# A change to a kernel

A Trainium2 kernel in raw Bass. Each change is traced through the code before it is run; then its result is given, and at the end why.

## The inputs

From the reference program:

~~~python
D_MODEL = 1024
BATCH = 1
SEQ = 1024
DEPTH = 1
HEAD_DIM = 64
BLOCK = 128
NEG_INF = -1e30
A_HEADS = 8
A_KV_HEADS = 2
A_WINDOW = 128
B_HEADS = 8
B_PATTERNS = ((128, 1), (512, 4), (2048, 16))
C_HEADS = 8
IDX_HEADS = 4
IDX_DIM = 64
TOPK_MAX = 256
D_HEADS = 8
N_BRANCH = 4
BRANCH_WIDTH = 8 * HEAD_DIM
N_ALIBI_HEADS = A_HEADS + B_HEADS + C_HEADS
D_FF = 2816
CONV_WIDTH = 3
LN_EPS = 1e-5
DEEPNORM_ALPHA = (2 * DEPTH) ** 0.25
DEEPNORM_BETA = (8 * DEPTH) ** -0.25
IN_SPLIT_SIZES = (
    A_HEADS * HEAD_DIM, A_KV_HEADS * HEAD_DIM, A_KV_HEADS * HEAD_DIM,
    B_HEADS * HEAD_DIM, B_HEADS * HEAD_DIM, B_HEADS * HEAD_DIM,
    C_HEADS * HEAD_DIM, HEAD_DIM, HEAD_DIM, IDX_HEADS * IDX_DIM, IDX_DIM, IDX_HEADS,
    D_HEADS * HEAD_DIM, D_HEADS * HEAD_DIM, D_HEADS * HEAD_DIM, D_HEADS,
)
IN_WIDTH = sum(IN_SPLIT_SIZES)
kernel_name = "hybrid_gated_parallel_mixer_deepnorm"
_drawn_inputs = setup_inputs
def setup_inputs(seed: int = 0) -> dict:
    key = jax.random.key(seed)
    ks = jax.random.split(key, 17)
    nrm = lambda k, shape, scale: jax.random.normal(k, shape, jnp.float32) * scale
    return {
        "x": nrm(ks[0], (BATCH, SEQ, D_MODEL), 1.0),
        "w_in": nrm(ks[1], (DEPTH, D_MODEL, IN_WIDTH), D_MODEL ** -0.5),
        "b_forget": jnp.linspace(1.0, 6.0, D_HEADS, dtype=jnp.float32)[None] + nrm(ks[2], (DEPTH, D_HEADS), 0.1),
        "sinks": nrm(ks[3], (DEPTH, A_HEADS), 0.5),
        "w_branch": nrm(ks[4], (DEPTH, N_BRANCH, BRANCH_WIDTH, D_MODEL), BRANCH_WIDTH ** -0.5),
        "w_gate": nrm(ks[5], (DEPTH, D_MODEL, N_BRANCH * D_MODEL), D_MODEL ** -0.5),
        "b_gate": nrm(ks[6], (DEPTH, N_BRANCH * D_MODEL), 0.1),
        "w_out": nrm(ks[7], (DEPTH, D_MODEL, D_MODEL), DEEPNORM_BETA * D_MODEL ** -0.5),
        "ln1_g": 1.0 + nrm(ks[8], (DEPTH, D_MODEL), 0.02),
        "ln1_b": nrm(ks[9], (DEPTH, D_MODEL), 0.02),
        "w_up": nrm(ks[10], (DEPTH, D_MODEL, D_FF), D_MODEL ** -0.5),
        "w_ffn_gate": nrm(ks[11], (DEPTH, D_MODEL, D_FF), D_MODEL ** -0.5),
        "conv_w": nrm(ks[12], (DEPTH, CONV_WIDTH, D_FF), CONV_WIDTH ** -0.5),
        "conv_b": nrm(ks[13], (DEPTH, D_FF), 0.02),
        "w_down": nrm(ks[14], (DEPTH, D_FF, D_MODEL), DEEPNORM_BETA * D_FF ** -0.5),
        "ln2_g": 1.0 + nrm(ks[15], (DEPTH, D_MODEL), 0.02),
        "ln2_b": nrm(ks[16], (DEPTH, D_MODEL), 0.02),
    }
def setup_inputs(seed=0):
    import zlib
    import numpy as np
    out = dict(_drawn_inputs(seed))
    spreads = {}
    factors = {'sinks': 6.62,
     'b_gate': 7.101,
     'ln1_g': 2.854,
     'ln1_b': 2.708,
     'conv_b': 8.0,
     'ln2_g': 2.863,
     'ln2_b': 2.858}
    for name, (base, spread) in spreads.items():
        noise = np.random.default_rng([zlib.crc32(name.encode()), seed]).standard_normal(out[name].shape)
        drawn = base * np.exp(spread * noise) if base else spread * noise
        out[name] = jnp.asarray(drawn.astype(out[name].dtype))
    for name, factor in factors.items():
        out[name] = (out[name] * factor).astype(out[name].dtype)
    return out
~~~

## The kernel

This version passes the check below. Parts that the changes do not touch are left out, as marked.

~~~python
import math
from contextlib import ExitStack
import numpy as np
import concourse.bass as bass
from concourse import mybir
F32 = mybir.dt.float32
F32R = mybir.dt.float32r
BF16 = mybir.dt.bfloat16
U32 = mybir.dt.uint32
U8 = mybir.dt.uint8
ALU = mybir.AluOpType
ACT = mybir.ActivationFunctionType
P = 128
D_MODEL = 1024
SEQ = 1024
NTOK = SEQ // P
NKT = D_MODEL // P
HALF = 512
HD = 64
# ... lines 20 to 23 left out
D_FF = 2816
NFF = D_FF // P
NCONV = 3
H_SLOTS = 8
LN_EPS = 1e-5
ALPHA = 2.0 ** 0.25
HUGE = 1e30
A, B, C, D = range(4)
# ... lines 32 to 44 left out
FIRST_TOPK = TOPK // P
SC_OFF = {}
# ... lines 47 to 51 left out
PT_SLOTS = 3
PROB_SLOTS = 3
# ... lines 54 to 66 left out
    def next(self, k=1):
        self.n += k
        return self.n
# ... lines 70 to 92 left out
BANK_OF = [sorted(set(_banks), key=_banks.index).index(g) for g in _banks]
# ... lines 94 to 145 left out
    at = {A: ((3, "q0", 0), (5, "q0", 1), (6, "q1", None)),
          C: ((8, "q0", 0), (14, "q0", 1), (16, "q1", None))}.get(
        br, ((3, "k0", 0), (6, "k0", 1), (10, "q0", 0), (14, "q", 1), (15, "q1", 0), (16, "k1", 0), (17, "k1", 1),
             (18, "v", 0), (21, "v", 1)))
# ... lines 150 to 174 left out
PRODUCTS = ([(0, 1), (1, 1), (0, 2), (1, 2)] + [(n, p) for n in range(2) for p in (6, 5, 7, 3, 4)]
            + [(n, p) for n in range(2, NFF) for p in (1, 6, 2, 5, 7, 3, 4)])
AT = {np_: q for q, np_ in enumerate(PRODUCTS)}
OP_SLOTS = 8
OP_EARLY = 4
OP_AHEAD = 6
# ... lines 181 to 190 stand in the diff
def pieces(n, size=HALF):
    return [(s, min(size, n - s)) for s in range(0, n, size)]
def build_layer(nc, x, w_in, b_forget, sinks, w_branch, w_gate, b_gate, w_out, ln1_g, ln1_b,
                w_up, w_ffn_gate, conv_w, conv_b, w_down, ln2_g, ln2_b, out):
    STEPS = steps()
    ctx = ExitStack()
    def sem(name):
        return ctx.enter_context(nc.semaphore(name))
    def sb(name, shape, dt=F32, scope=ctx):
        return scope.enter_context(nc.sbuf_tensor(name, shape, dt))
    with ctx:
        act_at = -(-nc.sbuf_base // 32) * 32
        act_hi = sb("act_hi", [P, NKT, SEQ], F32R)
        act_lo = sb("act_lo", [P, NKT, SEQ], F32R)
        w_raw = sb("w_raw", [P, 2, 1024])
        mid = sb("mid", [P, NKT, SEQ])
# ... lines 207 to 239 left out
        KB = 1024
        raw_at, wo_at = act_at + 64 * KB, mixer_at
        t23 = nc.alloc_sbuf_tensor_at("t23", [P, 4, 2, 2, HALF], F32R, offset=raw_at)
        gelu_s = nc.alloc_sbuf_tensor_at("gelu_s", [P, 2, SEQ], F32, offset=raw_at + 32 * KB)
        t4 = nc.alloc_sbuf_tensor_at("t4", [P, 2, 4, HALF], F32R, offset=raw_at + 40 * KB)
# ... lines 245 to 251 stand in the diff
        w_sum = nc.alloc_sbuf_tensor_at("w_sum", [P, 4, HALF], F32, offset=wo_at + 24 * KB)
        up_s = nc.alloc_sbuf_tensor_at("up_s", [P, SEQ], F32, offset=wo_at + 32 * KB)
# ... lines 254 to 269 stand in the diff
        chunk = [chunk2[:, 0:HALF], chunk2[:, HALF:1024]]
        obank = [obank2[:, 0:HALF], obank2[:, HALF:1024]]
        c_dram = nc.dram_tensor("c_forget", [HEADS, SEQ], F32, kind="Internal").ap()
# ... lines 273 to 278 stand in the diff
        late_params = sem("late_params")
# ... lines 280 to 289 left out
        turned_free = sem("turned_free")
# ... lines 291 to 294 left out
        t_lo = sem("t_lo")
# ... lines 296 to 299 left out
        op_lo = sem("op_lo")
        product_done = sem("product_done")
        first_taken = sem("first_taken")
        second_taken = sem("second_taken")
        combined = sem("combined")
        conv_set = sem("conv_set")
        conv_done = sem("conv_done")
        gelu_done = sem("gelu_done")
# ... lines 308 to 314 stand in the diff
        down_full = [sem(f"down_full{t}") for t in range(4)]
        down_free = [sem(f"down_free{t}") for t in range(4)]
# ... lines 317 to 340 left out
        split_done = sem("split_done")
# ... lines 342 to 345 left out
        ln_loaded = sem("ln_loaded")
        out_ready = sem("out_ready")
# ... lines 348 to 357 left out
        def stage(br):
            return mid[:, 3, :] if br in (B, D) else staged
        o_hi, o_lo = heads[:, 0:4, :], heads[:, 4:8, :]
# ... lines 361 to 367 stand in the diff
            if br == A:
# ... lines 369 to 384 left out
        def half_cols(h):
            return slice(h * HALF, (h + 1) * HALF)
# ... lines 387 to 395 left out
        def w_tile(src, c0, cols, kt=NKT):
# ... lines 397 to 464 left out
        def operand_source(n, p):
            if p in (1, 2):
                return up_raw[:, n % 2, (p - 1) * HALF:p * HALF]
            return gate_raw[:, n % 2, HALF:SEQ] if p == 4 else w_sum[:, SUM_OF[p], :]
        def product_place(n, p):
# ... lines 470 to 488 stand in the diff
            tiles, halves, splits, probs = (Tally(), Tally()), Tally(), Tally(), Tally()
# ... lines 490 to 694 left out
            for at, step in enumerate(STEPS):
# ... lines 696 to 819 left out
                elif kind == "up":
                    for q, (n, p) in enumerate(PRODUCTS):
# ... lines 822 to 846 left out
                        for k in range(4):
                            cols = tokens_of(k)
                            for m, (w, part) in enumerate(((hi, 0), (hi, 1), (lo, 0))):
                                moving = tokens(p, part, k)
                                dst = place.rearrange("p (j t) -> p j t", t=P) if p in (6, 7) else place
                                last = nc.tensor.matmul(dst, w[:, cols], moving,
                                                        start=(p in (1, 6, 5) and k == 0 and m == 0),
                                                        stop=(k == 3 and m == 2),
# ... lines 855 to 889 stand in the diff
            ring = Tally()
            def load_weights(source):
                dram, kt, cols, _k = source
                g = ring.next() - 1
                if g >= 2:
                    sp.wait_ge(lo_ready, g - 1)
                at = 0
# ... lines 897 to 901 left out
            def load_up(n):
                sp.dma_start(up_raw[:, n % 2, :].rearrange("p (k c) -> p k c", c=P), w_tile(w_up[0], n * P, P)
                             ).then_inc(up_loaded[n % 2], 16)
            def load_gate(n):
# ... lines 906 to 915 stand in the diff
            def store_h(n):
# ... lines 917 to 928 stand in the diff
                sp.dma_start(mid[:, t, :], x[0, t * P:(t + 1) * P, :]).then_inc(x_loaded[t], 16)
            def forget_bias(h):
                if h == 0:
                    sp.wait_ge(c_stored, 16)
                sp.wait_ge(bias_used, h + 1)
                sp.dma_start((bias, dist)[h % 2][:, :], c_dram[h].partition_broadcast(P)
                             ).then_inc(c_bias[h % 2], 16)
            for step in STEPS[3:]:
# ... lines 937 to 957 left out
                if step[0] == "outproj":
                    for row, t in enumerate(ROWS):
                        sp.wait_ge(split_done, O_SPLITS + row + 1)
                        sp.dma_start(mid[:, row, :], x[0, t * P:(t + 1) * P, :]).then_inc(x_loaded[t], 16)
                    for n in range(2):
                        load_up(n)
                    for row, t in enumerate(ROWS):
                        if row == NTOK - 1:
                            sp.wait_ge(*outproj_done[0])
                            for n in range(2):
                                load_gate(n)
# ... lines 969 to 1005 stand in the diff
                sp.wait_ge(out_ready, NTOK + s)
                sp.dma_start(out[0, (NTOK - 1) * P:, half_cols(s)], mid[:, NTOK - 1, half_cols(s)]
                             ).then_inc(out_stored, 16)
            sp.wait_ge(out_stored, 16 * (NTOK + 1))
        @block.scalar
        def _(act):
# ... lines 1012 to 1041 left out
            def part(dst, src, func=ACT.Copy, **kw):
                nc.scalar.activation(dst, src, func, **kw).then_inc(act_part, 1)
# ... lines 1044 to 1057 left out
            def take_first(n):
                act.wait_ge(product_done, AT[n, 1] + 1)
                if n >= 2:
                    act.wait_ge(combined, 5 * (n - 2) + COMBINED[4])
                nc.scalar.activation(first_s[:, n % 2, :], product_place(n, 1), ACT.Copy).then_inc(first_taken, 1)
            def gelu(n):
                act.wait_ge(conv_done, n + 1)
                if n >= 2:
                    act.wait_ge(h_stored[n % 2], 16 * (n // 2))
                elif n == 0:
                    act.wait_ge(t_lo, 16)
                    act.wait_ge(x1_stored[NTOK - 2], 16)
# ... lines 1070 to 1089 stand in the diff
                last = nc.scalar.activation(prob_slot(br, u)[:, 0:n], prob_slot(br, u)[:, 0:n], ACT.Exp,
                                            bias=att_stat(0, u), scale=-1.0, accum_out=att_stat(1, u))
                if u % 2 == 1:
                    if br == A:
                        last = nc.scalar.activation(att_pair(2, u // 2), att_pair(0, u // 2), ACT.Exp,
                                                    bias=sink[:, h:h + 1])
                    last.then_inc(exp_done, 1)
# ... lines 1097 to 1179 left out
            for step in STEPS:
# ... lines 1181 to 1296 left out
                elif kind == "outproj":
# ... lines 1298 to 1303 left out
                    def x1_hi(row):
# ... lines 1305 to 1314 left out
                        else:
                            if j == 0:
                                act.wait_ge(lo_ready, len(ring_list))
                            else:
                                act.wait_ge(t_lo, 4 * j)
# ... lines 1320 to 1325 left out
                    for row in range(NTOK):
                        tiles[(row + 1) % 2].next()
                        if row >= 1:
# ... lines 1329 to 1335 stand in the diff
                    operands(AT[0, 5])
                    x1_hi(NTOK - 1)
                elif kind == "up":
                    for q in range(2, len(PRODUCTS)):
# ... lines 1340 to 1350 left out
                        elif p == 3:
# ... lines 1352 to 1354 left out
                            act.wait_ge(second_taken, n + 1)
                            act.wait_ge(combined, 5 * n + COMBINED[3])
                            if n >= 1:
                                act.wait_ge(h_ready, n)
                            nc.scalar.activation(conv_s[:, :], up_s[:, :], ACT.Identity, scale=convw[:, 2, n:n + 1],
                                                 bias=convb[:, n:n + 1]).then_inc(conv_set, 1)
                        elif p == 4:
                            if n == LAST:
                                split_h(2)
# ... lines 1364 to 1388 stand in the diff
            def own(ins):
                ins.then_inc(pool_step, 1)
                pool.wait_ge(pool_step, own_steps.next())
            def split_weights(n=1):
                for _ in range(n):
# ... lines 1394 to 1396 left out
                    nc.gpsimd.tensor_tensor(split_into(1, g), w_raw[:, g % 2, 0:kt * cols],
                                            split_into(0, g).bitcast(F32),
                                            ALU.subtract).then_inc(lo_ready, 1)
            ops = Tally()
            def operands(last):
                while ops.n <= min(last, len(PRODUCTS) - 1):
                    q = ops.next() - 1
                    pool.wait_ge(op_hi, q + 1)
                    nc.gpsimd.tensor_tensor(operand(q, 1), operand_source(*PRODUCTS[q]), operand(q, 0).bitcast(F32),
                                            ALU.subtract).then_inc(op_lo, 1)
# ... lines 1407 to 1413 stand in the diff
                                        base=0, pattern=[[-1, P]], channel_multiplier=1))
# ... lines 1415 to 1436 left out
            for step in STEPS:
# ... lines 1438 to 1460 left out
                if step[0] == "outproj":
                    for j in range(4):
                        if j == 3:
                            operands(AT[0, 5])
                        for i, p in enumerate((6, 5, 7, 4)):
                            pool.wait_ge(t_hi, 4 * j + i + 1)
                            nc.gpsimd.tensor_tensor(token_block(p, 1, j), t_source(p, 2 * j + 1),
                                                    token_block(p, 0, j).bitcast(F32), ALU.subtract).then_inc(t_lo, 1)
                        if j >= 1:
                            operands(2 * j - 1)
# ... lines 1471 to 1480 stand in the diff
            chunks, obanks, parts, own_steps = Tally(), Tally(), Tally(), Tally()
            tiles, halves, pts, exps_done, keys = (Tally(), Tally()), Tally(), Tally(), Tally(), Tally()
            def own(ins):
                ins.then_inc(vec_step, 1)
                dve.wait_ge(vec_step, own_steps.next())
# ... lines 1486 to 1730 left out
            def v_lo():
                for c in range(2):
                    t = chunk_in().rearrange("p (t h c) -> p t h c", h=2, c=HD)
                    b = slice(4 * c, 4 * c + 4)
                    lo_part(v_view[:, b, :, HD:P], t, v_view[:, b, :, 0:HD]).then_inc(chunk_free, 1)
            def lo_part(dst, src, hi, waits=1):
# ... lines 1737 to 1770 stand in the diff
                    q = summed.next() - 1
                    n, p = PRODUCTS[q]
# ... lines 1773 to 1775 left out
                    a1, a2, b1, b2 = up[:, 0:HALF], up[:, HALF:SEQ], gate[:, 0:HALF], gate[:, HALF:SEQ]
                    s5, s6, s7, s3 = (w_sum[:, k, :] for k in range(4))
                    if n >= 1:
                        dve.wait_ge(op_lo, AT[n - 1, {6: 5}.get(p, p)] + 1)
# ... lines 1780 to 1806 left out
            for step in STEPS:
# ... lines 1808 to 1992 left out
                elif kind == "up":
# ... lines 1994 to 2002 left out
                    for q in range(4, len(PRODUCTS)):
# ... lines 2004 to 2027 left out
                        elif p == 4:
# ... lines 2029 to 2033 left out
                            for back in (1, 2):
                                ins = nc.vector.scalar_tensor_tensor(
                                    conv_s[:, back:SEQ], up_s[:, 0:SEQ - back],
                                    convw[:, NCONV - 1 - back, n:n + 1], conv_s[:, back:SEQ], ALU.mult, ALU.add)
                                if back == 1:
# ... lines 2039 to 2083 stand in the diff
    out = []
    pv, banks = 0, 2
# ... lines 2086 to 2111 left out
~~~

## The check

Each version is built for the chip and then run in the instruction-level simulator with its race detector on. The run must end, and the outputs must be finite and agree with the reference within bounds. A version can fail by a data race, a semaphore race, a deadlock, NaN or inf, wrong values, a read of memory that it has not written, or a refusal by the build. The simulator fills memory that was never written with NaN and refuses most reads of bytes that still belong to an earlier tile.

## Change 1, to the kernel above

~~~diff
--- before.py
+++ after.py
@@ -181,10 +181,20 @@
 SUM_OF = {5: 0, 6: 1, 7: 2, 3: 3}
 COMBINED = {6: 1, 5: 2, 7: 3, 3: 4, 4: 5}
 LAST = NFF - 1
-DN_SLOTS = 6
-DN_AHEAD = 4
-DN_TAIL = 5
-NORMED = [NFF + 5 + 4 * t for t in range(4)]
+KFF = NFF // 2
+DN_PRODUCTS = (6, 1, 7, 2, 4, 5, 3)
+DN_PLACE = {6: 0, 7: 0, 4: 0, 3: 0, 1: 1, 2: 1, 5: 1}
+NDOWN = KFF * len(DN_PRODUCTS)
+DN_ADDED = {6: ((1, 0),), 1: ((0, 1), (1, 0), (1, 1)), 7: ((1, 1),), 2: ((0, 0),), 4: ((0, 1),),
+            5: ((1, 1), (1, 0)), 3: ((1, 0),)}
+DN_FIRST = ((6, (1, 0)), (1, (0, 1)), (1, (1, 1)), (2, (0, 0)))
+NORMED = [5 * KFF + 2 + 3 * t for t in range(4)]
+DN_SUM = {5: 0, 6: 1, 7: 2, 3: 3, 4: 3}
+DN_SLOTS = 12
+DN_RAW = 4
+DN_AHEAD = 8
+DN_TAIL = 6
+ROWS_AT = [12, 14, 16, 18, 3, 5, 7, 9]
 T_MADE = {5: 1, 6: 2, 7: 3, 4: 4}
 ROWS = [t + 4 * u for t in range(4) for u in range(2)]
 OUT_ORDER = [(row, range(s, s + 4)) for s in (0, 4) for row in range(2)] + [(row, range(NKT)) for row in range(2, NTOK)]
@@ -245,7 +255,7 @@
         h_in = nc.alloc_sbuf_tensor_at("h_in", [P, 2, NKT, SEQ], F32, offset=act_at)
         op_early = nc.alloc_sbuf_tensor_at("op_early", [P, OP_EARLY, 2, HALF], F32R, offset=wo_at + 64 * KB)
         up_raw = nc.alloc_sbuf_tensor_at("up_raw", [P, 2, 1024], F32, offset=wo_at + 80 * KB)
-        dn_hi = nc.alloc_sbuf_tensor_at("dn_hi", [P, 2, 1024], F32R, offset=wo_at + 88 * KB)
+        dn_hi = nc.alloc_sbuf_tensor_at("dn_hi", [P, 4, HALF], F32R, offset=wo_at + 88 * KB)
         t_sum = nc.alloc_sbuf_tensor_at("t_sum", [P, 2, HALF], F32, offset=wo_at + 97 * KB)
         op_late = nc.alloc_sbuf_tensor_at("op_late", [P, OP_SLOTS - OP_EARLY, 2, HALF], F32R, offset=wo_at)
         gate_raw = nc.alloc_sbuf_tensor_at("gate_raw", [P, 2, 1024], F32, offset=wo_at + 16 * KB)
@@ -254,16 +264,17 @@
         gate_s = nc.alloc_sbuf_tensor_at("gate_s", [P, SEQ], F32, offset=wo_at + 36 * KB)
         conv_s = nc.alloc_sbuf_tensor_at("conv_s", [P, SEQ], F32, offset=wo_at + 40 * KB)
         first_s = nc.alloc_sbuf_tensor_at("first_s", [P, 2, HALF], F32, offset=wo_at + 44 * KB)
-        dn_raw = nc.alloc_sbuf_tensor_at("dn_raw", [P, 2, 1024], F32, offset=wo_at + 48 * KB)
-        dn_more = nc.alloc_sbuf_tensor_at("dn_more", [P, 2, 2, 1024], F32R, offset=wo_at + 64 * KB)
-        dn_last = nc.alloc_sbuf_tensor_at("dn_last", [P, 2, 2, 1024], F32R, offset=raw_at + 40 * KB)
-        dn_lo = nc.alloc_sbuf_tensor_at("dn_lo", [P, 2, 1024], F32R, offset=wo_at + 56 * KB)
+        row_stat = nc.alloc_sbuf_tensor_at("row_stat", [P, NTOK, 24], F32, offset=wo_at + 44 * KB)
+        dn_raw = nc.alloc_sbuf_tensor_at("dn_raw", [P, DN_RAW, HALF], F32, offset=wo_at + 48 * KB)
+        dn_more = nc.alloc_sbuf_tensor_at("dn_more", [P, 4, 2, HALF], F32R, offset=wo_at + 64 * KB)
+        dn_last = nc.alloc_sbuf_tensor_at("dn_last", [P, 4, 2, HALF], F32R, offset=raw_at + 40 * KB)
+        dn_lo = nc.alloc_sbuf_tensor_at("dn_lo", [P, 4, HALF], F32R, offset=wo_at + 56 * KB)
+        dn_sums = nc.alloc_sbuf_tensor_at("dn_sums", [P, 4, HALF], F32, offset=wo_at + 56 * KB)
         projection = ExitStack()
         wo_late = sb("wo_late", [P, 2, 4, D_MODEL], F32R, projection)
         wo_early = sb("wo_early", [P, 2, 4, D_MODEL], F32R, projection)
         projection.close()
         ln_gb = {1: (bias, dist), 2: (conv_s, up_s)}
-        h_hi, h_lo = act_hi[:, :, 0:HALF], act_lo[:, :, 0:HALF]
         pair = [ctx.enter_context(nc.psum_tensor(f"pair{k}", [P, 1024], F32)) for k in range(2)]
         chunk2 = ctx.enter_context(nc.psum_tensor("chunk2", [P, 1024], F32))
         obank2 = ctx.enter_context(nc.psum_tensor("obank2", [P, 1024], F32))
@@ -273,6 +284,7 @@
         merged_dram = nc.dram_tensor("merged_sum", [len(SPILLED), P, SEQ], F32, kind="Internal").ap()
         x1_dram = nc.dram_tensor("x1_rows", [SEQ, D_MODEL], F32, kind="Internal").ap()
         h_dram = nc.dram_tensor("hidden", [D_FF, SEQ], F32, kind="Internal").ap()
+        down_dram = nc.dram_tensor("down_sums", [NFF, P, 4 * HALF], F32, kind="Internal").ap()
         x_loaded = [sem(f"x_loaded{t}") for t in range(NTOK)]
         forget_set = sem("forget_set")
         params_loaded = sem("params_loaded")
@@ -308,7 +320,10 @@
         h_ready = sem("h_ready")
         h_stored = [sem(f"h_stored{k}") for k in range(2)]
         h_loaded = [sem(f"h_loaded{k}") for k in range(H_SLOTS)]
-        dn_loaded = [sem(f"dn_loaded{k}") for k in range(2)]
+        dn_loaded = [sem(f"dn_loaded{k}") for k in range(DN_RAW)]
+        sum_loaded = sem("sum_loaded")
+        down_summed = sem("down_summed")
+        sums_stored = sem("sums_stored")
         dn_hi_ready = sem("dn_hi_ready")
         dn_lo_ready = sem("dn_lo_ready")
         down_used = sem("down_used")
@@ -361,7 +376,9 @@
         ring_list = []
         split_order = []
         tile_released = []
-        def ln_stat(t):
+        def ln_stat(t, which):
+            if which == 2:
+                return row_stat[:, t, :]
             return stat[:, 16 + 24 * (t % 2):40 + 24 * (t % 2)]
         def prob_slot(br, u):
             k, w = u // 2 % PROB_SLOTS, u % 2
@@ -470,19 +487,35 @@
             w = n % 2
             return (pair[1][:, half_cols(w)], pair[0][:, half_cols(w)], obank[w])[PLACE[p]]
         outproj_done = []
+        SUM_STEPS = ({5: 2, 7: 2}, {2: 2, 5: 1, 7: 1}, {2: 2, 5: 2})
+        early_down = [(LAST, p) for p in (2, 5, 7, 3)]
         def x_bank(n):
             return (chunk, obank)[n // 2 % 2][n % 2]
         def h_slot(n):
-            return h_in[:, n // 4 % 2, n % 4, HALF:SEQ]
-        down_banks = (pair[1], chunk2, obank2, pair[0])
+            return h_in[:, n // 4 % 2, n % 4, 0:HALF]
+        def h_parts(n):
+            s = n % H_SLOTS
+            return [both[:, 4 + s, 0:HALF] if s < 4 else both[:, s - 4, HALF:SEQ] for both in (act_hi, act_lo)]
+        down_places = ((pair[1][:, half_cols(0)], pair[1][:, half_cols(1)], chunk[0], chunk[1]),
+                       (pair[0][:, half_cols(0)], pair[0][:, half_cols(1)], obank[0], obank[1]))
+        def down_reads(i, t):
+            return sum(len(DN_ADDED[p]) for p in DN_PRODUCTS[:i + 1])
         def down_released(n):
-            return (down_full[3], 2) if n == NFF - 1 else (down_used, n + (n < NFF))
+            i, k = n // KFF, n % KFF
+            return (down_full[3], i + 1) if k == KFF - 1 else (down_used, n - i + 1)
         def down_weights(n):
             s = n % DN_SLOTS
-            if s < 2:
+            if s < 4:
                 return dn_hi[:, s, :], dn_lo[:, s, :]
-            both = (dn_more, dn_last)[s // 2 - 1]
-            return both[:, s % 2, 0, :], both[:, s % 2, 1, :]
+            both = (dn_more, dn_last)[s // 4 - 1]
+            at = (s + 2 * (s < 8)) % 4
+            return both[:, at, 0, :], both[:, at, 1, :]
+        def summed_tile(n):
+            if n == LAST:
+                return [w_sum[:, 0:2, :], w_sum[:, 2:4, :]]
+            if n == LAST - 1:
+                return [tile[:, 0, :].rearrange("p (s x) -> p s x", s=2) for tile in (gate_raw, up_raw)]
+            return [dn_sums[:, 0:2, :], dn_sums[:, 2:4, :]]
         @block.tensor
         def _(pe):
             ring, chunks, obanks, pvs = Tally(), Tally(), Tally(), Tally()
@@ -855,35 +888,36 @@
                                                         skip_group_check=p in (2, 7, 4, 3))
                         last.then_inc(product_done, 1)
                 elif kind == "down":
-                    for half in range(2):
-                        together = NFF - DN_TAIL * half
-                        order = [(t, (k,), (0, HALF)) for k in range(together) for t in range(4)]
-                        order += [(t, range(together, NFF), (s,)) for t in range(4 * half) for s in (0, HALF)]
+                    for at_product, p in enumerate(DN_PRODUCTS):
+                        banks = down_places[DN_PLACE[p]]
+                        together = KFF - DN_TAIL if p == DN_PRODUCTS[-1] else KFF
+                        order = [(t, (k,)) for k in range(together) for t in range(4)]
+                        order += [(t, range(together, KFF)) for t in range(4) if together < KFF]
                         rows = {}
-                        for t, ks, ss in order:
-                            if ks[0] == 0 and half == 0:
-                                pe.wait_ge(*((second_taken, NFF), (turned_free, 4), (combined, 5 * LAST + COMBINED[3]),
-                                             (combined, 5 * NFF))[t])
+                        for t, ks in order:
+                            if ks[0] == 0 and at_product == 0:
+                                pe.wait_ge(*((second_taken, NFF) if t < 2 else (turned_free, 4)))
+                            elif ks[0] == 0 and at_product == 1:
+                                pe.wait_ge(combined, 5 * NFF)
                             elif ks[0] == 0:
-                                pe.wait_ge(down_free[t], 1)
+                                pe.wait_ge(down_free[t], down_reads(at_product - 2, t))
                             for k in ks:
-                                n = half * NFF + k
+                                n = at_product * KFF + k
                                 if k not in rows:
                                     pe.wait_ge(dn_hi_ready, n + 1)
                                     pe.wait_ge(dn_lo_ready, n + 1)
                                     pe.wait_ge(split_done, splits.next())
                                     rows[k] = down_weights(n)
                                 hi, lo = rows[k]
-                                slot = n % H_SLOTS
-                                for s in ss:
-                                    for m, (l, r) in enumerate(((h_hi, hi), (h_hi, lo), (h_lo, hi))):
-                                        last = nc.tensor.matmul(down_banks[t][:, s:s + HALF],
-                                                                l[:, slot, t * P:(t + 1) * P], r[:, s:s + HALF],
-                                                                start=(k == 0 and m == 0),
-                                                                stop=(k == NFF - 1 and m == 2))
-                                    if k == NFF - 1:
-                                        last.then_inc(down_full[t], 1)
-                                if t == 3 and k < together and k < NFF - 1:
+                                h_hi, h_lo = h_parts(n)
+                                for m, (l, r) in enumerate(((h_hi, hi), (h_hi, lo), (h_lo, hi))):
+                                    last = nc.tensor.matmul(banks[t], l[:, t * P:(t + 1) * P], r,
+                                                            start=(p in (6, 1, 5, 3) and k == 0 and m == 0),
+                                                            stop=(k == KFF - 1 and m == 2),
+                                                            skip_group_check=p in (7, 4, 2))
+                                if k == KFF - 1:
+                                    last.then_inc(down_full[t], 1)
+                                elif t == 3 and k < together:
                                     last.then_inc(down_used, 1)
         @block.sync
         def _(sp):
@@ -906,10 +940,33 @@
                 sp.dma_start(gate_raw[:, n % 2, :].rearrange("p (k c) -> p k c", c=P),
                              w_tile(w_ffn_gate[0], n * P, P)).then_inc(gate_loaded[n % 2], 16)
             def load_down(n):
-                k = n % NFF
-                if n >= 2:
-                    sp.wait_ge(dn_lo_ready, n - 1)
-                sp.dma_start(dn_raw[:, n % 2, :], w_down[0, k * P:(k + 1) * P, :]).then_inc(dn_loaded[n % 2], 16)
+                p, k = DN_PRODUCTS[n // KFF], n % KFF
+                if n >= DN_RAW:
+                    sp.wait_ge(dn_lo_ready, n - DN_RAW + 1)
+                if p in (1, 2, 4):
+                    row = (k + (p != 1) * KFF) * P
+                    src = w_down[0, row:row + P, half_cols(p == 4)]
+                else:
+                    sp.wait_ge(sums_stored, 32 * (k + 1))
+                    src = down_dram[k, :, half_cols(DN_SUM[p])]
+                sp.dma_start(dn_raw[:, n % DN_RAW, :], src).then_inc(dn_loaded[n % DN_RAW], 16)
+            def load_sum_inputs(n):
+                if n >= 1:
+                    sp.wait_ge(down_summed, 4 * n)
+                flat = t_sum[:, :, :].rearrange("p s x -> p (s x)")
+                if n < KFF:
+                    sp.dma_start(flat, w_down[0, n * P:(n + 1) * P, :]).then_inc(sum_loaded, 16)
+                    sp.dma_start(dn_raw[:, 0:2, :].rearrange("p s x -> p (s x)"),
+                                 w_down[0, (n + KFF) * P:(n + KFF + 1) * P, :]).then_inc(sum_loaded, 16)
+                else:
+                    k = n - KFF
+                    sp.wait_ge(h_stored[k % 2], 16 * (k // 2 + 1))
+                    sp.dma_start(flat, h_dram[k * P:(k + 1) * P, :]).then_inc(sum_loaded, 16)
+            def store_sums(n):
+                sp.wait_ge(down_summed, 4 * (n + 1))
+                for s, tile in enumerate(summed_tile(n)):
+                    sp.dma_start(down_dram[n, :, s * SEQ:(s + 1) * SEQ].rearrange("p (s x) -> p s x", s=2), tile
+                                 ).then_inc(sums_stored, 16)
             def store_out(t):
                 sp.wait_ge(out_ready, t + 1)
                 sp.dma_start(out[0, t * P:(t + 1) * P, :], mid[:, t, :]).then_inc(out_stored, 16)
@@ -917,12 +974,17 @@
                 sp.wait_ge(h_ready, n + 1)
                 sp.dma_start(h_dram[n * P:(n + 1) * P, :], gelu_s[:, n % 2, :]).then_inc(h_stored[n % 2], 16)
             def load_h(n):
-                half, k = n // NFF, n % NFF
+                p, k = DN_PRODUCTS[n // KFF], n % KFF
                 if n >= H_SLOTS:
                     sp.wait_ge(split_done, DOWN_SPLITS + n - H_SLOTS + 1)
-                sp.wait_ge(h_stored[k % 2], 16 * (k // 2 + 1))
-                sp.dma_start(h_slot(n), h_dram[k * P:(k + 1) * P, half_cols(half)]
-                             ).then_inc(h_loaded[n % H_SLOTS], 16)
+                if p in (1, 2, 3):
+                    row = k + (p != 1) * KFF
+                    sp.wait_ge(h_stored[row % 2], 16 * (row // 2 + 1))
+                    src = h_dram[row * P:(row + 1) * P, half_cols(p == 3)]
+                else:
+                    sp.wait_ge(sums_stored, 32 * (KFF + k + 1))
+                    src = down_dram[KFF + k, :, half_cols(DN_SUM[p])]
+                sp.dma_start(h_slot(n), src).then_inc(h_loaded[n % H_SLOTS], 16)
             load_weights(ring_sources(STEPS[1])[0])
             ring.next()
             for t in range(4, NTOK):
@@ -969,37 +1031,45 @@
                         sp.wait_ge(x1_ready, row + 1)
                         sp.dma_start(x1_dram[t * P:(t + 1) * P, :], mid[:, row, :]).then_inc(x1_stored[row], 16)
                 if step[0] == "up":
-                    load_down(0)
-                    load_down(1)
+                    sp.wait_ge(t_lo, 16)
+                    load_sum_inputs(0)
                     for n in range(NFF):
                         if n + 2 < NFF:
                             sp.wait_ge(op_lo, AT[n, 4] + 1)
                             load_up(n + 2)
                             load_gate(n + 2)
                         if n == LAST:
-                            sp.wait_ge(product_done, AT[LAST, 5] + 1)
+                            sp.wait_ge(product_done, AT[LAST, 1] + 1)
                             for m in range(H_SLOTS):
                                 load_h(m)
-                        else:
+                        if n >= 1:
+                            load_sum_inputs(n)
+                            store_sums(n - 1)
+                        if n == KFF + 1:
+                            for m in range(DN_RAW):
+                                load_down(m)
+                        if n < LAST:
                             store_h(n)
                 if step[0] == "down":
-                    for n in range(2 * NFF):
-                        if n + 2 < 2 * NFF:
-                            load_down(n + 2)
-                        if n + H_SLOTS < 2 * NFF:
+                    for n in range(NDOWN):
+                        if n + DN_RAW < NDOWN:
+                            load_down(n + DN_RAW)
+                        if n + H_SLOTS < NDOWN:
                             load_h(n + H_SLOTS)
-                        if n == 3:
+                        if n == 1:
                             store_h(LAST)
-                        if n - 4 in NORMED:
-                            store_out(NORMED.index(n - 4))
-                        t = n - 4
-                        if 0 <= t < NTOK:
+                            store_sums(LAST)
+                        if n in ROWS_AT:
+                            t = ROWS_AT.index(n)
                             sp.wait_ge(product_done, len(PRODUCTS))
                             sp.wait_ge(x1_stored[ROWS.index(t)], 16)
                             if t >= 6:
+                                sp.wait_ge(down_summed, 4 * NFF)
                                 for k in range(2):
                                     sp.wait_ge(h_stored[k], 16 * (NFF // 2))
                             sp.dma_start(mid[:, t, :], x1_dram[t * P:(t + 1) * P, :]).then_inc(x_loaded[t], 16)
+                        if n - 9 in NORMED:
+                            store_out(NORMED.index(n - 9))
             for t in range(4, NTOK - 1):
                 store_out(t)
             for s in range(2):
@@ -1070,20 +1140,22 @@
                     act.wait_ge(x1_stored[NTOK - 1], 16)
                 nc.scalar.activation(gelu_s[:, n % 2, :], conv_s[:, :], ACT.Gelu_apprx_tanh).then_inc(gelu_done, 1)
             def split_down(n):
-                act.wait_ge(dn_loaded[n % 2], 16 * (n // 2 + 1))
+                act.wait_ge(dn_loaded[n % DN_RAW], 16 * (n // DN_RAW + 1))
                 if n >= DN_SLOTS:
                     act.wait_ge(*down_released(n - DN_SLOTS))
-                elif n >= 2:
-                    act.wait_ge(product_done, len(PRODUCTS))
-                nc.scalar.activation(down_weights(n)[0], dn_raw[:, n % 2, :], ACT.Copy).then_inc(dn_hi_ready, 1)
-            def ln_root(t):
+                elif n >= 4:
+                    act.wait_ge(product_done, len(PRODUCTS) if n >= 6 else AT[LAST, 1] + 1)
+                nc.scalar.activation(down_weights(n)[0], dn_raw[:, n % DN_RAW, :], ACT.Copy).then_inc(dn_hi_ready, 1)
+            def ln_root(t, which):
                 act.wait_ge(vec_part, vparts.next())
-                part(ln_stat(t)[:, 4:5], ln_stat(t)[:, 3:4], ACT.Sqrt)
+                part(ln_stat(t, which)[:, 4:5], ln_stat(t, which)[:, 3:4], ACT.Sqrt)
             def split_h(n):
                 if n >= H_SLOTS:
                     act.wait_ge(*down_released(n - H_SLOTS))
+                elif n in (0, 4):
+                    act.wait_ge(product_done, AT[LAST, 5 if n else 2] + 1)
                 act.wait_ge(h_loaded[n % H_SLOTS], 16 * (n // H_SLOTS + 1))
-                part(h_hi[:, n % H_SLOTS, :], h_slot(n))
+                part(h_parts(n)[0], h_slot(n))
             def exps(br, pr, u):
                 h, e, i, k0, n = units_of(br, pr)[u]
                 act.wait_ge(pair_free[0], tiles[0].next())
@@ -1329,7 +1401,7 @@
                             x1_hi(row - 1)
                         if row == NTOK - 1:
                             take_first(0)
-                        ln_root(row)
+                        ln_root(row, 1)
                         if row in (5, 6):
                             operands(2 * row - 9)
                     take_first(1)
@@ -1364,25 +1436,26 @@
                                 split_h(3)
                             if n in (0, LAST):
                                 gelu(n)
-                        if (n, p) in ((LAST - 1, 6), (LAST - 1, 5)):
-                            split_down(p == 5)
+                        if (n, p) in early_down:
+                            split_down(early_down.index((n, p)))
                 elif kind == "down":
                     for n in range(4, H_SLOTS):
                         split_h(n)
-                    act.wait_ge(h_ready, NFF)
-                    act.dma_start(conv_s[:, :], ln2_g[0].partition_broadcast(P)).then_inc(ln_loaded, 16)
-                    act.dma_start(up_s[:, :], ln2_b[0].partition_broadcast(P)).then_inc(ln_loaded, 16)
-                    for n in range(2, DN_AHEAD):
                         split_down(n)
-                    for n in range(2 * NFF):
-                        if n + DN_AHEAD < 2 * NFF:
+                    assert DN_AHEAD == H_SLOTS and len(early_down) == 4
+                    for n in range(NDOWN):
+                        if n + DN_AHEAD < NDOWN:
                             split_down(n + DN_AHEAD)
-                        if n + H_SLOTS < 2 * NFF:
+                        if n + H_SLOTS < NDOWN:
                             split_h(n + H_SLOTS)
-                        if n + 3 in NORMED:
-                            ln_root(NORMED.index(n + 3))
+                        if n == 2 * KFF:
+                            act.wait_ge(h_ready, NFF)
+                            act.dma_start(conv_s[:, :], ln2_g[0].partition_broadcast(P)).then_inc(ln_loaded, 16)
+                            act.dma_start(up_s[:, :], ln2_b[0].partition_broadcast(P)).then_inc(ln_loaded, 16)
+                        if n - 1 in NORMED:
+                            ln_root(NORMED.index(n - 1), 2)
                     for t in range(4, NTOK):
-                        ln_root(t)
+                        ln_root(t, 2)
         @block.gpsimd
         def _(pool):
             ring, sums, own_steps = Tally(), Tally(), Tally()
@@ -1407,7 +1480,9 @@
             def split_down(n):
                 pool.wait_ge(dn_hi_ready, n + 1)
                 hi, lo = down_weights(n)
-                nc.gpsimd.tensor_tensor(lo, dn_raw[:, n % 2, :], hi.bitcast(F32),
+                if n == 0:
+                    pool.wait_ge(sums_stored, 32 * (LAST - 1))
+                nc.gpsimd.tensor_tensor(lo, dn_raw[:, n % DN_RAW, :], hi.bitcast(F32),
                                         ALU.subtract).then_inc(dn_lo_ready, 1)
             own(nc.gpsimd.memset(ident[:], 0.0))
             own(nc.gpsimd.affine_select(out=ident[:], in_=ident[:], compare_op=ALU.not_equal, fill=1.0,
@@ -1471,10 +1546,8 @@
                 if step[0] == "up":
                     for q in range(len(PRODUCTS)):
                         operands(q)
-                        if PRODUCTS[q] in ((LAST, 6), (LAST, 2)):
-                            split_down(PRODUCTS[q][1] == 2)
                 if step[0] == "down":
-                    for n in range(2, 2 * NFF):
+                    for n in range(NDOWN):
                         split_down(n)
         @block.vector
         def _(dve):
@@ -1737,34 +1810,73 @@
                 for _ in range(waits):
                     act_wrote()
                 return nc.vector.scalar_tensor_tensor(dst, src, 1.0, hi.bitcast(F32), ALU.mult, ALU.subtract)
-            def ln_partial(t, s):
-                own(nc.vector.bn_stats(ln_stat(t)[:, 8 + 6 * s:14 + 6 * s], mid[:, t, half_cols(s)]))
-            def ln_variance(t):
-                st = ln_stat(t)
+            def ln_partial(t, s, which):
+                own(nc.vector.bn_stats(ln_stat(t, which)[:, 8 + 6 * s:14 + 6 * s], mid[:, t, half_cols(s)]))
+            def ln_variance(t, which):
+                st = ln_stat(t, which)
                 own(nc.vector.bn_aggr(st[:, 0:2], st[:, 8:20]))
                 nc.vector.tensor_scalar(st[:, 3:4], st[:, 1:2], LN_EPS, None, ALU.add).then_inc(vec_part, 1)
-            def ln_sums(t):
-                ln_partial(t, 0)
-                ln_partial(t, 1)
-                ln_variance(t)
+            def ln_sums(t, which):
+                ln_partial(t, 0, which)
+                ln_partial(t, 1, which)
+                ln_variance(t, which)
             def centred(t, which, cols=slice(0, SEQ)):
-                return nc.vector.scalar_tensor_tensor(mid[:, t, cols], mid[:, t, cols], ln_stat(t)[:, 0:1],
-                                                      ln_gb[which][0][:, cols], ALU.subtract, ALU.mult)
-            def ln_inverse(t):
+                return nc.vector.scalar_tensor_tensor(mid[:, t, cols], mid[:, t, cols],
+                                                      ln_stat(t, which)[:, 0:1], ln_gb[which][0][:, cols], ALU.subtract, ALU.mult)
+            def ln_inverse(t, which):
                 act_wrote()
-                own(nc.vector.reciprocal(ln_stat(t)[:, 2:3], ln_stat(t)[:, 4:5]))
+                own(nc.vector.reciprocal(ln_stat(t, which)[:, 2:3], ln_stat(t, which)[:, 4:5]))
             def scaled(t, which, cols=slice(0, SEQ)):
-                return nc.vector.scalar_tensor_tensor(mid[:, t, cols], mid[:, t, cols], ln_stat(t)[:, 2:3],
-                                                      ln_gb[which][1][:, cols], ALU.mult, ALU.add)
+                return nc.vector.scalar_tensor_tensor(mid[:, t, cols], mid[:, t, cols],
+                                                      ln_stat(t, which)[:, 2:3], ln_gb[which][1][:, cols], ALU.mult, ALU.add)
             def layer_norm(t, which):
-                ln_sums(t)
+                ln_sums(t, which)
                 own(centred(t, which))
-                ln_inverse(t)
+                ln_inverse(t, which)
                 return scaled(t, which)
             def split_h(n):
-                lo_part(h_lo[:, n % H_SLOTS, :], h_slot(n), h_hi[:, n % H_SLOTS, :]).then_inc(split_done, 1)
+                hi, lo = h_parts(n)
+                lo_part(lo, h_slot(n), hi).then_inc(split_done, 1)
             def minus(dst, a, b, op=ALU.subtract):
                 return nc.vector.scalar_tensor_tensor(dst, a, 1.0, b, ALU.mult, op)
+            def operand_sums():
+                for n in range(NFF):
+                    first, out = t_sum[:, :, :], summed_tile(n)
+                    if n < KFF:
+                        second = dn_raw[:, 0:2, :]
+                        dve.wait_ge(sum_loaded, 32 * (n + 1))
+                    else:
+                        second = gelu_s[:, n % 2, :].rearrange("p (s x) -> p s x", s=2)
+                        dve.wait_ge(sum_loaded, 16 * (KFF + n + 1))
+                        dve.wait_ge(h_ready, n + 1)
+                    if n == LAST:
+                        dve.wait_ge(op_lo, AT[LAST, 3] + 1)
+                    elif n == LAST - 1:
+                        dve.wait_ge(op_lo, AT[n, 4] + 1)
+                    elif n >= 1:
+                        dve.wait_ge(sums_stored, 32 * n)
+                    (a1, b1), (a2, b2) = ([tile[:, s, :] for s in range(2)] for tile in (first, second))
+                    s5, s6, s7, s_last = (out[s // 2][:, s % 2, :] for s in range(4))
+                    if n < KFF:
+                        minus(s5, b1, b2, ALU.add).then_inc(down_summed, 1)
+                    else:
+                        minus(s5, b1, a1).then_inc(down_summed, 1)
+                    yield
+                    if n < KFF:
+                        minus(s7, a1, b1).then_inc(down_summed, 1)
+                    else:
+                        minus(s7, b2, b1).then_inc(down_summed, 1)
+                    yield
+                    dve.wait_ge(down_summed, 4 * n + 1)
+                    if n < KFF:
+                        minus(s6, s5, a1).then_inc(down_summed, 1)
+                    else:
+                        minus(s6, b2, s5).then_inc(down_summed, 1)
+                    yield
+                    dve.wait_ge(down_summed, 4 * n + 3)
+                    minus(s_last, a2, s6).then_inc(down_summed, 1)
+                    yield
+            summing = operand_sums()
             summed = Tally()
             def weight_sums(last):
                 while summed.n <= min(last, len(PRODUCTS) - 1):
@@ -2039,45 +2151,65 @@
                                     own(ins)
                             ins.then_inc(conv_done, 1)
                         weight_sums(q + OP_AHEAD + 1)
+                        for _step in range(SUM_STEPS[min(max(n - 1, 0), 1) + (n == LAST)].get(p, 0) if n else 0):
+                            next(summing)
+                    split_h(4)
+                    split_h(5)
                     gated_h(LAST)
                 elif kind == "down":
-                    def residual(t, s=None):
-                        dve.wait_ge(x_loaded[t], 48)
-                        dve.wait_ge(down_full[t % 4], 2 * (t // 4) + (2 if s is None else 1 + s))
-                        cols = slice(0, SEQ) if s is None else half_cols(s)
-                        nc.vector.scalar_tensor_tensor(mid[:, t, cols], mid[:, t, cols], ALPHA,
-                                                       down_banks[t % 4][:, cols],
-                                                       ALU.mult, ALU.add).then_inc(down_free[t % 4], 1)
-                        dve.wait_ge(down_free[t % 4], t // 4 + 1 + (s or 0))
-                    for n in range(4, H_SLOTS):
+                    def add_product(i, t):
+                        p = DN_PRODUCTS[i]
+                        place = down_places[DN_PLACE[p]][t]
+                        dve.wait_ge(down_full[t], i + 1)
+                        for tokens_half, s in DN_ADDED[p]:
+                            row = mid[:, 4 * tokens_half + t, half_cols(s)]
+                            if (p, (tokens_half, s)) in DN_FIRST:
+                                dve.wait_ge(x_loaded[4 * tokens_half + t], 48)
+                                nc.vector.scalar_tensor_tensor(row, row, ALPHA, place, ALU.mult, ALU.add
+                                                               ).then_inc(down_free[t], 1)
+                            else:
+                                minus(row, row, place, ALU.add).then_inc(down_free[t], 1)
+                    def added(t):
+                        dve.wait_ge(down_free[t], adds[t])
+                    adds = [0] * 4
+                    for _step in range(4):
+                        next(summing)
+                    for n in range(6, H_SLOTS):
                         split_h(n)
-                    for n in range(2 * NFF):
-                        if n == NFF - 1:
-                            for t in range(4):
-                                residual(t)
-                        if n + H_SLOTS < 2 * NFF:
+                    for n in range(NDOWN):
+                        if n + H_SLOTS < NDOWN:
                             split_h(n + H_SLOTS)
-                        if n + 4 in NORMED:
-                            ln_sums(NORMED.index(n + 4))
-                        if n + 3 in NORMED:
+                        i, t = n // KFF - 1, n % KFF
+                        if i >= 0 and t < 4:
+                            if i >= 1:
+                                added(t)
+                            add_product(i, t)
+                            adds[t] = down_reads(i, t)
+                        if n in NORMED:
+                            t = NORMED.index(n)
+                            added(t)
+                            ln_sums(t, 2)
+                        if n - 1 in NORMED:
                             dve.wait_ge(ln_loaded, 64)
-                            own(centred(NORMED.index(n + 3), 2))
-                            ln_inverse(NORMED.index(n + 3))
-                        if n + 2 in NORMED:
-                            scaled(NORMED.index(n + 2), 2).then_inc(out_ready, 1)
-                    for t in range(4, NTOK - 1):
-                        residual(t)
-                        layer_norm(t, 2).then_inc(out_ready, 1)
-                    t = NTOK - 1
-                    for s in range(2):
-                        residual(t, s)
-                        ln_partial(t, s)
-                    ln_variance(t)
-                    for s in range(2):
-                        own(centred(t, 2, half_cols(s)))
-                    ln_inverse(t)
-                    for s in range(2):
-                        scaled(t, 2, half_cols(s)).then_inc(out_ready, 1)
+                            own(centred(NORMED.index(n - 1), 2))
+                            ln_inverse(NORMED.index(n - 1), 2)
+                        if n - 2 in NORMED:
+                            scaled(NORMED.index(n - 2), 2).then_inc(out_ready, 1)
+                    for t in range(4, NTOK):
+                        added(t - 4)
+                        ln_partial(t, 1, 2)
+                    for t in range(4, NTOK):
+                        add_product(len(DN_PRODUCTS) - 1, t - 4)
+                        adds[t - 4] = down_reads(len(DN_PRODUCTS) - 1, t - 4)
+                        added(t - 4)
+                        ln_partial(t, 0, 2)
+                        ln_variance(t, 2)
+                        cols = [half_cols(s) for s in range(2)] if t == NTOK - 1 else [slice(0, SEQ)]
+                        for c in cols:
+                            own(centred(t, 2, c))
+                        ln_inverse(t, 2)
+                        for c in cols:
+                            scaled(t, 2, c).then_inc(out_ready, 1)
 def bank_closes(br, j, c):
     return BANK_EDGE[j][1] and c == len(group_chunks(br, j)) - 1
 def released_chunks():
~~~

### Trace

1. Hunks, in order.
- Constants: the down projection becomes 7 products over KFF=11 tiles (Strassen/Winograd form), NDOWN=77; DN_SLOTS 12, DN_RAW 4.
- Buffers: `dn_hi`, `dn_lo`, `dn_raw`, `dn_more`, `dn_last` become half-width; `dn_sums` shares wo_at+56K with `dn_lo`; `row_stat` shares wo_at+44K with `first_s`; `down_dram` is new.
- Semaphores: `sum_loaded`, `down_summed`, `sums_stored`, four `dn_loaded`.
- Helpers: `h_parts` reuses act_hi/act_lo; `down_places` gives 8 half banks; `summed_tile`.
- PE, SP, ACT, Pool and DVE loops are rewritten.

2. Algebra. For n<KFF, with W1=(a1,b1) and W2=(a2,b2): s5=b1+b2? Winograd on B=[[a1,b1],[a2,b2]] needs S5=b1-a1, S6=b2-S5, S7=b2-b1, S8=S6-a2. The h side (n>=KFF) has first = `t_sum` = h row k, second = `gelu_s` = h row n: s5=b1-a1, s7=b2-b1, s6=b2-s5, s_last=a2-s6. On the weight side s5=b1+b2 where (a1,b1) are columns 0 and 1 of w row k, and b1,b2 are from first and second.
   For `(a1, b1), (a2, b2)` the unpacking is over `tile in (first, second)`, so a1=first[0], b1=first[1], a2=second[0], b2=second[1].
   With w11=a1, w12=b1, w21=a2, w22=b2 a standard A-side set is w21+w22, S1-w11, w11-w21, w12-S2. The transposed set is S1=w12+w22, S2=S1-w11, S3=w11-w12, S4=w21-S2. The code's s5, s6, s7, s_last match that set.
   The h side for the transposed product out=h^T W has out^T=W^T h, so A=W^T, B=h with b11=a1, b12=b1, b21=a2, b22=b2: T1=b12-b11, T2=b22-T1, T3=b22-b12, T4=T2-b21. The code's s_last is a2-s6 = -T4.
   Winograd: P1=A11B11, P2=A12B21, P3=S4B22, P4=A22T4, P5=S1T1, P6=S2T2, P7=S3T3.
   C11=P1+P2; C12=P1+P6+P5+P3; C21=P1+P6+P7-P4; C22=P1+P6+P7+P5. C12 indexes (w column 0, tokens 1), that is (1,0); C21 is (0,1).

3. Do the banks give this? Bank 0 takes 6, 7, then 4, then 3; `start` only for 6, 1, 5, 3. DN_ADDED after 6 gives (1,0) P6; after 7 gives (1,1) P6+P7; after 4 gives (0,1) P6+P7-P4. Bank 1: 1 to (0,1),(1,0),(1,1); 2 adds P1+P2 to (0,0); 5 restarts for (1,1),(1,0). 3 restarts for (1,0). All four sums match step 2. Operands: p=3 takes the S4 weight (`DN_SUM[3]=3`) and h row k+KFF, half 1 = B22. p=4 takes weight row k+KFF, half 1 = w22 and the h sum at index 3. p=1 and p=2 read half 0. Right.

4. DN_FIRST applies ALPHA to (1,0) at 6, (0,1) and (1,1) at 1, and (0,0) at 2. Each row half is scaled before any plain add: for (1,1), product 1 precedes 7; for (0,1), product 1 precedes 4. This closes.

5. Bank handover. At product i>=2 the PE waits `down_free[t] >= down_reads(i-2, t)`: i=2 waits 1, i=3 waits 4, i=4 waits 5, i=5 waits 6, i=6 waits 7. These are the cumulative reads through product i-2, which used the other place group, or the same one? Places by order: 6:0, 1:1, 7:0, 2:1, 4:0, 5:1, 3:0. They alternate, so i-2 is the same place. At i=0 group 0 (pair[1], chunk) waits `second_taken` and `turned_free`; pair[1] holds up's p=1 and p=2 (PLACE is hidden). At i=1 pair[0] and obank wait `combined` 5*NFF. This closes on printed lines.

6. DVE: does an add wait reach only finished work? `add_product(i,t)` runs at n=(i+1)*11+t, needing `down_full[t] >= i+1`. Product i's last matmul needs the split of tile 11i+10, issued when n+8=11i+10, so earlier. PE then runs on product i+1 without needing these adds until i+2, at tile 11(i+2). Its splits for n+8 lie ahead, but `split_h(n+8)` waits on ACT, which waits `down_released(n)`; at n=11(i+1)+t that needs PE to finish tile n. PE at n needs only the reads of product i-1, done at DVE positions up to 11i+3. No cycle. For the last product, `together`=5: tiles 71 to 76 are t-major, and `down_used` is not raised for them. `down_released(n)` for ACT is called for n up to 68, and n=68 has k=2. Splits of weights go up to 76-12=64, which is k=9 of product 5: (down_used, 64-5+1=60). `down_used` is raised 10 times per product: after product 5 tile k=9 the count is 60. Right. For k=10, `down_full[3]` i+1 holds.

7. Slots: weights 12 and h 8. `h_parts` s<4 is act_hi[:,4+s,0:HALF], s>=4 is act_hi[:,s-4,HALF:SEQ]. h_in at act_at is [P,2,NKT,SEQ] F32 = 64 KB, the same bytes as act_hi and act_lo; `h_slot(n)` uses h_in[:, n//4%2, n%4, 0:HALF], i.e. rows 0–3 left halves of each. These are disjoint from both parts. Loading waits `product_done` AT[LAST,1]+1. Do later products of LAST still read those act rows? Products 1 and 2 use x1 quadrants; at (LAST) order is 1,6,2,5,7,3,4. Rows 0–3 left (k-half 0, tokens 0) is the operand of p=1 alone in Winograd, while p=2 reads rows 4–7 left, matching split_h(0)'s wait on product 2. Rows 0–3 right are waited to product 5, where split_h(4) stands. The code places sums for p in (6,5,7,4) outside act; p=3 then needs one raw quadrant, rows 4–7 right, which no part uses. The waits are consistent with this.

8. Dn weights 0–3 land in `dn_hi` and `dn_lo`; the latter shares bytes with `dn_sums`. Pool n==0 waits `sums_stored >= 32*20`=640, which covers summed tiles 0–19, all the users of `dn_sums` (20 and 21 use other tiles). Since loads are serial on SP, could the count 640 be met by tile 20's stores instead? Tile 20's computation: n==LAST-1=20 waits `op_lo`, not `sums_stored`. So stores of tile 20 may be in flight while tile 19's are unfinished. `store_sums(19)` is issued at SP n=20, `store_sums(20)` at n=21. The sum 640 could be made of 18–19 partials plus 20's increments, as the Trainium skill warns for two DMAs in flight sharing one semaphore. However `load_down` for p=6 tiles waits 32*(k+1), and `load_h` waits more. Continued in step 9.

9. Which issues are in flight together? Tile n for 1 to 19 waits `dve.wait_ge(sums_stored, 32 * n)`, so when SP sees `down_summed` 80 (tile 19 done), 608 has been reached from tiles 0–18 in full. SP at n=20 issues `store_sums(19)`, giving a possible 640. At n=21 SP runs `load_h(0..7)`, whose largest wait is 32*(11+7+1)=608, then `load_sum_inputs(21)`, which waits `down_summed` 84 and `h_stored[0]` for row 10, then `store_sums(20)`. DVE tile 20 takes the `n == LAST - 1` arm and waits `op_lo`, plus `h_ready` and `sum_loaded` for an input load issued before `store_sums(19)`. No line waits for store 19. Stores 19 and 20 therefore overlap, four DMAs on one semaphore, possible total 672.

10. Waits for 640 with that overlap: Pool's `pool.wait_ge(sums_stored, 32 * (LAST - 1))` follows Pool's last `operands`; and `load_h(8)`, issued at down n=0, waits 32*(11+8+1)=640 and reads `down_dram[19]`. Pool's can be met by, say, 16 from tile 20 while one store of tile 19 is unfinished. Does same-queue issue order save it? The Trainium skill's DMA page says completion is not FIFO per issuing engine and asks for one semaphore per in-flight slot. It does not. `load_h(9)` waits 672 before `store_sums(LAST)` is issued, and `load_h(10)` waits 704, the whole total, so those two are sound.

11. Deadlock at the seam: `load_h(9)` precedes `store_sums(LAST)` on SP and waits for no sums' store after store 20, already issued. DVE's last `next(summing)` steps need `sum_loaded` from n=21, already issued. `load_down(4)` waits Pool's first split, which waits 640. No cycle.

12. Other overlays. Weight slots 4 and 5 sit at `dn_more[:, 2:4]`, over `op_early` slots 2 and 3. With 154 products, slot 3 last holds q=147, product (LAST,1), which matches the wait AT[LAST,1]+1; slots 6 and later wait for all products. `dn_raw[0:2]` is read by sums 0–10 and reloaded at SP n=12, after `down_summed` 48. `gelu_s` for tile n is summed during tile n+1, ahead of `conv_done` for n+2. `gate_raw` and `w_sum` reuse is guarded by `op_lo`. These hold.

13. Weighing: algebra, slots, banks and waits close, with one exception. The 640 wait on `sums_stored` can be satisfied by increments from tile 20's stores while tile 19's remain open. That is a semaphore ambiguity first, and behind it a possible overwrite of `dn_sums`. Real timing leaves store 19 long finished, so values would be right, but a race detector judges ordering. The forecast is a semaphore race, with a pass possible if the detector treats one queue's stores as ordered.

Verdict before the run: it fails with a semaphore race (chance of passing: 36 in 100).

### Result

The version failed with a semaphore race.

~~~text
SemaphoreRace: SP (I-13303) increments semaphore 166:sums_stored from 640 to 656 and is not ordered after Pool (I-18376)'s wait for it >= 640, which can be met by SP (I-13278) (incremented it to 624), SP (I-13279) (incremented it to 640) and also by SP (I-13279) (incremented it to 640) and this update: on hardware the wait may pass after either.
~~~

## Trying a fix

Steps 9 and 10 found this. I-13278 and I-13279 are tile 19's stores, raising `sums_stored` to 624 and 640; tile 20's reaches 656 without awaiting them, so Pool's wait for 640 is ambiguous. The repair tried here orders `store_sums(20)` after 640.

~~~diff
--- before.py
+++ after.py
@@ -965,4 +965,6 @@
             def store_sums(n):
                 sp.wait_ge(down_summed, 4 * (n + 1))
+                if n >= 1:
+                    sp.wait_ge(sums_stored, 32 * n)
                 for s, tile in enumerate(summed_tile(n)):
                     sp.dma_start(down_dram[n, :, s * SEQ:(s + 1) * SEQ].rearrange("p (s x) -> p s x", s=2), tile
~~~

Before each pair of stores, SP now sees every earlier pair complete, so 656 comes after the increments that form 640. For tiles 1 to 19 the DVE wait already implies this, and for tile 21 the wait of `load_h(9)` for 672 does. Only store 19 is newly awaited, and it is already issued, so no cycle arises. The remaining risk is a second fault in the overlays or in left-out lines that the first message hid. Chance of passing: 77 in 100.

The patched version passed the check.

The pass confirms that the race is gone. The patch cures the fault: store 20 is issued only once store 19 has landed, at the price of their overlap, and SP's later transfers wait behind it. Of the waits it adds, only that one is new order. By the rule below, a wait for 640 in the DVE arm `elif n == LAST - 1:` would also serve, though it was not run. The patched version was not run on a chip.

## Why change 1 failed

The rule, for a `wait_ge` that rests on DMA increments which its engine does not yet know complete, is that an increment which the wait did not count must be ordered after that wait, or after the increments that it counted. It is settled behaviour of the check, and the Trainium skill's DMA page gives the reason: with two DMAs in flight on one semaphore, the count does not show which has landed.

For tiles 1 to 19, `dve.wait_ge(sums_stored, 32 * n)` gave that order; the arm `elif n == LAST - 1:` replaces it by a wait on `op_lo`.

A chip is exposed too: Pool's first `dn_lo` write lands on `dn_sums` bytes that store 19 may still be reading.

The trace in hindsight. The forecast was right, for the right cause. Steps 8 to 10 decided it.

Step 1 is false in "8 half banks": each place is 512 F32, 2 KiB, a whole bank.

Step 13's "so values would be right" is a guess; the DMA page reports stale reads from such sharing.

Step 5 closed "on printed lines" although `PLACE` is left out. Step 7 says that the sums for products 6, 5, 7 and 4 lie outside act, but `token_block` is left out, and `split_h(4)` waiting for product 5 suggests that the sums of product 5 lie in rows 0–3 right. Step 8's "18–19 partials" is wrong about store 18, as step 9 shows: tile 19 waits for 608, so store 18 has landed in full. Step 12 places q=147 in slot 3, but `operand`, which maps q to its slot, is left out.

The second doubt, `load_h(8)` at 640, is not named by the message. In the patched version it still waits 640, and SP issues store 20 only after seeing that count. The pass supports steps 2 to 6 in the simulator.

To carry over. When DMA stores share one counting semaphore and one iteration swaps its wait for another, check whether the next store can be issued before the previous one has landed, and whether an intermediate wait value can then be met by either.
